# Output-projection stage reordered so that one loaded weight block serves several token quarters: step order, weight staging, operand preparation and per-quarter bookkeeping

A Trainium2 kernel in Tile, reviewed for correctness before it was run.

## The reference

~~~python
import jax, jax.numpy as jnp
from jax import lax
import numpy as np
D_MODEL = 1024
BATCH = 1
SEQ = 2048
DEPTH = 1
PLE_DIM = 256
MIX_WIDTH = D_MODEL
GDN_WIDTH = MIX_WIDTH // 2
HGRN_WIDTH = MIX_WIDTH - GDN_WIDTH
HEAD_DIM = 128
GDN_HEADS = GDN_WIDTH // HEAD_DIM
HGRN_HEADS = HGRN_WIDTH // HEAD_DIM
CONV_WIDTH = 4
GDN_CHUNK = 64
HGRN_CHUNK = 16
D_FF = 4 * D_MODEL
EPS = 1e-6
OFF_GDN_QKV = 0
OFF_GDN_Z = OFF_GDN_QKV + 3 * GDN_WIDTH
OFF_GDN_A = OFF_GDN_Z + GDN_WIDTH
OFF_GDN_B = OFF_GDN_A + GDN_HEADS
OFF_HG_F = OFF_GDN_B + GDN_HEADS
OFF_HG_I = OFF_HG_F + HGRN_WIDTH
OFF_HG_Q = OFF_HG_I + HGRN_WIDTH
OFF_HG_G = OFF_HG_Q + HGRN_WIDTH
IN_COLS = OFF_HG_G + HGRN_WIDTH
kernel_name = 'hymba_gdn_hgrn2_sandwich_ple'
def rms_norm(x, w):
    xf = x.astype(jnp.float32)
    xf = xf * lax.rsqrt(jnp.mean(xf * xf, axis=-1, keepdims=True) + EPS)
    return (xf * w.astype(jnp.float32)).astype(x.dtype)
def gated_head_norm(o, w, z):
    o = o * lax.rsqrt(jnp.mean(o * o, axis=-1, keepdims=True) + EPS)
    return o * w.astype(jnp.float32) * jax.nn.silu(z)
def l2norm(t):
    return t * lax.rsqrt(jnp.sum(t * t, axis=-1, keepdims=True) + EPS)
def causal_depthwise_conv(x, w):
    k_w = w.shape[0]
    xp = jnp.pad(x, ((0, 0), (k_w - 1, 0), (0, 0)))
    return lax.conv_general_dilated(xp, w[:, None, :], window_strides=(1,), padding='VALID',
                                    dimension_numbers=('NWC', 'WIO', 'NWC'),
                                    feature_group_count=x.shape[-1])
def gated_delta_rule_chunked(q, k, v, g, beta):
    bsz, t_len, nh, dk = q.shape
    dv = v.shape[-1]
    c = GDN_CHUNK
    n = t_len // c
    q = q * (dk ** -0.5)
    q, k, v = (t.transpose(0, 2, 1, 3).reshape(bsz, nh, n, c, t.shape[-1]) for t in (q, k, v))
    g, beta = (t.transpose(0, 2, 1).reshape(bsz, nh, n, c) for t in (g, beta))
    gc = jnp.cumsum(g, axis=-1)
    causal = jnp.tril(jnp.ones((c, c), bool))
    strict = jnp.tril(jnp.ones((c, c), bool), -1)
    decay = jnp.exp(jnp.where(causal, gc[..., :, None] - gc[..., None, :], -jnp.inf))
    k_beta = k * beta[..., None]
    v_beta = v * beta[..., None]
    lmat = jnp.einsum('bhncd,bhnsd->bhncs', k_beta, k) * decay
    a_mat = jnp.eye(c, dtype=jnp.float32) + jnp.where(strict, lmat, 0.0)
    solve = lambda rhs: lax.linalg.triangular_solve(a_mat, rhs, left_side=True, lower=True,
                                                    unit_diagonal=True)
    u = solve(v_beta)
    w = solve(k_beta * jnp.exp(gc)[..., None])
    qk = jnp.einsum('bhncd,bhnsd->bhncs', q, k) * decay
    qg = q * jnp.exp(gc)[..., None]
    k_tail = k * jnp.exp(gc[..., -1:] - gc)[..., None]
    chunk_decay = jnp.exp(gc[..., -1])
    xs = tuple(jnp.moveaxis(t, 2, 0) for t in (u, w, qk, qg, k_tail, chunk_decay))
    def step(s, inp):
        u_n, w_n, qk_n, qg_n, kt_n, cd_n = inp
        v_new = u_n - jnp.einsum('bhcd,bhde->bhce', w_n, s)
        o = jnp.einsum('bhcd,bhde->bhce', qg_n, s) + jnp.einsum('bhcs,bhse->bhce', qk_n, v_new)
        s = s * cd_n[..., None, None] + jnp.einsum('bhcd,bhce->bhde', kt_n, v_new)
        return s, o
    s0 = jnp.zeros((bsz, nh, dk, dv), jnp.float32)
    _, o = lax.scan(step, s0, xs)
    return o.transpose(1, 0, 3, 2, 4).reshape(bsz, t_len, nh, dv)
def hgrn2_chunked(q, k, v, log_f):
    bsz, t_len, nh, dk = q.shape
    dv = v.shape[-1]
    c = HGRN_CHUNK
    n = t_len // c
    to_chunks = lambda t: jnp.moveaxis(t.reshape(bsz, n, c, nh, t.shape[-1]), 1, 0)
    bc = jnp.cumsum(to_chunks(log_f), axis=2)
    causal = jnp.tril(jnp.ones((c, c), bool))[None, :, :, None, None]
    def step(s, inp):
        q_n, k_n, v_n, b_n = inp
        pair = jnp.exp(jnp.where(causal, b_n[:, :, None] - b_n[:, None, :], -jnp.inf))
        att = jnp.einsum('bihd,bjhd,bijhd->bhij', q_n, k_n, pair)
        o = jnp.einsum('bhij,bjhe->bihe', att, v_n) + jnp.einsum('bihd,bhde->bihe', q_n * jnp.exp(b_n), s)
        b_last = b_n[:, -1]
        s = s * jnp.exp(b_last)[..., None] + jnp.einsum('bjhd,bjhe->bhde',
                                                         k_n * jnp.exp(b_last[:, None] - b_n), v_n)
        return s, o
    s0 = jnp.zeros((bsz, nh, dk, dv), jnp.float32)
    _, o = lax.scan(step, s0, (to_chunks(q), to_chunks(k), to_chunks(v), bc))
    return jnp.moveaxis(o, 0, 1).reshape(bsz, t_len, nh, dv)
def setup_inputs(seed: int = 0) -> dict:
    key = jax.random.key(seed)
    ks = jax.random.split(key, 20)
    f32 = jnp.float32
    nrm = lambda k, shape, scale: scale * jax.random.normal(k, shape, f32)
    gain = lambda k, shape: 1.0 + 0.02 * jax.random.normal(k, shape, f32)
    return {
        'x': jax.random.normal(ks[0], (BATCH, SEQ, D_MODEL), f32),
        'p': jax.random.normal(ks[1], (DEPTH, BATCH, SEQ, PLE_DIM), f32),
        'pre_mix_norm': gain(ks[2], (DEPTH, D_MODEL)),
        'w_in': nrm(ks[3], (DEPTH, D_MODEL, IN_COLS), D_MODEL ** -0.5),
        'gdn_conv': nrm(ks[4], (DEPTH, CONV_WIDTH, 3 * GDN_WIDTH), CONV_WIDTH ** -0.5),
        'gdn_a_log': jnp.log(jax.random.uniform(ks[5], (DEPTH, GDN_HEADS), f32, 1.0, 16.0)),
        'gdn_dt_bias': nrm(ks[6], (DEPTH, GDN_HEADS), 0.1),
        'gdn_norm': gain(ks[7], (DEPTH, HEAD_DIM)),
        'hgrn_lb_logits': nrm(ks[8], (DEPTH, HGRN_WIDTH), 1.0),
        'hgrn_norm': gain(ks[9], (DEPTH, HEAD_DIM)),
        'w_out': nrm(ks[10], (DEPTH, MIX_WIDTH, D_MODEL), MIX_WIDTH ** -0.5),
        'post_mix_norm': gain(ks[11], (DEPTH, D_MODEL)),
        'pre_mlp_norm': gain(ks[12], (DEPTH, D_MODEL)),
        'w_mlp_up': nrm(ks[13], (DEPTH, D_MODEL, D_FF), D_MODEL ** -0.5),
        'w_mlp_down': nrm(ks[14], (DEPTH, D_FF, D_MODEL), D_FF ** -0.5),
        'post_mlp_norm': gain(ks[15], (DEPTH, D_MODEL)),
        'w_ple_proj': nrm(ks[16], (DEPTH, PLE_DIM, D_MODEL), PLE_DIM ** -0.5),
        'ple_norm': gain(ks[17], (DEPTH, D_MODEL)),
        'w_ple_gate': nrm(ks[18], (DEPTH, D_MODEL, D_MODEL), D_MODEL ** -0.5),
    }
def reference(x, p, pre_mix_norm, w_in, gdn_conv, gdn_a_log, gdn_dt_bias, gdn_norm,
              hgrn_lb_logits, hgrn_norm, w_out, post_mix_norm, pre_mlp_norm, w_mlp_up,
              w_mlp_down, post_mlp_norm, w_ple_proj, ple_norm, w_ple_gate):
    f32 = jnp.float32
    bsz, t_len, _ = x.shape
    lb_cum = jnp.cumsum(jax.nn.softmax(hgrn_lb_logits.astype(f32), axis=0), axis=0)
    lower_bounds = lb_cum - lb_cum[0:1]
    h = x
    for i in range(DEPTH):
        hn = rms_norm(h, pre_mix_norm[i])
        proj = jnp.einsum('btd,dc->btc', hn, w_in[i]).astype(f32)
        qkv = proj[..., OFF_GDN_QKV:OFF_GDN_Z]
        z_gdn = proj[..., OFF_GDN_Z:OFF_GDN_A].reshape(bsz, t_len, GDN_HEADS, HEAD_DIM)
        a_gdn = proj[..., OFF_GDN_A:OFF_GDN_B]
        b_gdn = proj[..., OFF_GDN_B:OFF_HG_F]
        f_pre = proj[..., OFF_HG_F:OFF_HG_I].reshape(bsz, t_len, HGRN_HEADS, HEAD_DIM)
        i_hg = proj[..., OFF_HG_I:OFF_HG_Q].reshape(bsz, t_len, HGRN_HEADS, HEAD_DIM)
        q_hg = proj[..., OFF_HG_Q:OFF_HG_G].reshape(bsz, t_len, HGRN_HEADS, HEAD_DIM)
        g_hg = proj[..., OFF_HG_G:IN_COLS].reshape(bsz, t_len, HGRN_HEADS, HEAD_DIM)
        qkv = jax.nn.silu(causal_depthwise_conv(qkv, gdn_conv[i].astype(f32)))
        q_a, k_a, v_a = jnp.split(qkv, 3, axis=-1)
        q_a = l2norm(q_a.reshape(bsz, t_len, GDN_HEADS, HEAD_DIM))
        k_a = l2norm(k_a.reshape(bsz, t_len, GDN_HEADS, HEAD_DIM))
        v_a = v_a.reshape(bsz, t_len, GDN_HEADS, HEAD_DIM)
        beta = jax.nn.sigmoid(b_gdn)
        g_dec = -jnp.exp(gdn_a_log[i].astype(f32)) * jax.nn.softplus(a_gdn + gdn_dt_bias[i].astype(f32))
        o_a = gated_delta_rule_chunked(q_a, k_a, v_a, g_dec, beta)
        o_a = gated_head_norm(o_a, gdn_norm[i], z_gdn)
        lb = lower_bounds[i].reshape(HGRN_HEADS, HEAD_DIM)
        log_f = jnp.logaddexp(jax.nn.log_sigmoid(f_pre), jnp.log(lb) + jax.nn.log_sigmoid(-f_pre))
        k_b = (1.0 - lb) * jax.nn.sigmoid(-f_pre)
        o_b = hgrn2_chunked(jax.nn.silu(q_hg), k_b, i_hg, log_f)
        o_b = gated_head_norm(o_b, hgrn_norm[i], g_hg)
        mix = jnp.concatenate([o_a.reshape(bsz, t_len, GDN_WIDTH),
                               o_b.reshape(bsz, t_len, HGRN_WIDTH)], axis=-1).astype(h.dtype)
        mix_out = jnp.einsum('btc,cd->btd', mix, w_out[i])
        h = h + rms_norm(mix_out, post_mix_norm[i])
        u = jnp.einsum('btd,df->btf', rms_norm(h, pre_mlp_norm[i]), w_mlp_up[i])
        y = jnp.einsum('btf,fd->btd', jnp.square(jax.nn.relu(u)), w_mlp_down[i])
        h = h + rms_norm(y, post_mlp_norm[i])
        e = rms_norm(jnp.einsum('bte,ed->btd', p[i], w_ple_proj[i]), ple_norm[i])
        gate = jax.nn.sigmoid(jnp.einsum('btd,de->bte', h, w_ple_gate[i]))
        h = h + e * gate
    return h
_drawn_inputs = setup_inputs
def setup_inputs(seed=0):
    import zlib
    import numpy as np
    out = dict(_drawn_inputs(seed))
    spreads = {}
    factors = {'gdn_a_log': 4.188,
     'gdn_dt_bias': 8.0,
     'gdn_norm': 21.2,
     'hgrn_norm': 15.867,
     'post_mix_norm': 10.544,
     'pre_mlp_norm': 14.339,
     'post_mlp_norm': 18.501,
     'ple_norm': 36.394}
    for name, (base, spread) in spreads.items():
        noise = np.random.default_rng([zlib.crc32(name.encode()), seed]).standard_normal(out[name].shape)
        drawn = base * np.exp(spread * noise) if base else spread * noise
        out[name] = __import__('jax').numpy.asarray(drawn.astype(out[name].dtype))
    for name, factor in factors.items():
        out[name] = (out[name] * factor).astype(out[name].dtype)
    return out
~~~

## The kernel before

This version passed the check below.

Parts that the change does not touch are left out, as marked.

~~~python
from contextlib import ExitStack
from functools import partial
import numpy as np
import concourse.bass as bass
import concourse.tile as tile
from concourse import mybir
from concourse._compat import with_exitstack
F32 = mybir.dt.float32
F32R = mybir.dt.float32r
BF16 = mybir.dt.bfloat16
U32 = mybir.dt.uint32
AF = mybir.ActivationFunctionType
ALU = mybir.AluOpType
AX = mybir.AxisListType
PSUM = bass.MemoryType.PSUM
DRAM = bass.MemoryType.DRAM
P = 128
T = 2048
D = 1024
KD = D // P
QT = 512
NQ = T // QT
NC = QT // P
FF = 4096
PLE = 256
EPS = 1e-6
LEVELS = (1, 2, 4, 8, 16, 32, 64)
SB = 32
NB = P // SB
GR = P // (NC * NB)
GC = SB // GR
R_PREMIX, R_POSTMIX, R_PREMLP, R_POSTMLP, R_PLE = 0, 8, 16, 24, 32
R_GNORM, R_HNORM, R_LB, R_CONV = 40, 41, 42, 46
N_ROWS = R_CONV + 48
C_IDENT, C_NEG, C_UNIT, C_MASK = 0, 1, 3, 4
N_CONST = C_MASK + len(LEVELS)
OUT_STEPS = (1, 5) + tuple(range(7, 20)) + (20, 26)
MLP_STEPS = (1, 5) + tuple(range(7, 25, 2))
AMID_STEPS = (1, 5) + tuple(range(12, 39, 3))
A_STEPS = ((3, 6, 7, 8, 9, 10, 12, 14) + tuple(range(16, 24)) + (24, 26, 28, 30, 32, 34, 36)
           + tuple(o for c in range(38, 54, 4) for o in (c, c + 1.5, c + 2.5))
           + (53, 55, 57, 59, 60, 61, 63, 64))
I_STEPS = (22,)
B_STEPS = (24, 26, 28, 30, 32, 34, 36, 38, 40, 42, 44, 45, 46, 48, 50, 52, 53, 54, 56, 57)
A_AHEAD = (-8, -6)
A_FIRST = (3, 7, 8, 8, 9, 10, 12, 14) + tuple(range(16, 24)) + (24, 26, 29, 32, 34, 36, 37)
A_LAST = (A_STEPS[:16] + (24, 25, 27, 28, 29, 30, 31) + tuple(range(32, 44))
          + (44, 46, 48, 49, 50, 51, 53, 54))
B_LAST = tuple(range(24, 34)) + (35, 36, 37, 39, 41, 42, 43, 44, 46, 47)
LAST = 44
def constants():
# ... lines 52 to 57 left out
    c[:, C_UNIT] = (i % SB == GC * (j % GR) + i // SB)
    for n, s in enumerate(LEVELS):
        if s == 1:
            m = j // 2 == i % (P // 2)
# ... lines 62 to 66 left out
def trunk(ctx, tc, x, xT, pT, vecs, w_in, w_ab, gdn_a_log, gdn_dt_bias, w_out, w_up, w_down,
          w_ple, w_gate, consts, out):
    nc = tc.nc
    V, S, G, PE = nc.vector, nc.scalar, nc.gpsimd, nc.tensor
    cp = ctx.enter_context(tc.tile_pool(name="cp", bufs=1))
    ra = ctx.enter_context(tc.tile_pool(name="ra", bufs=10))
    wctx = ctx.enter_context(ExitStack())
    wp = wctx.enter_context(tc.tile_pool(name="wp", bufs=3, side="right"))
    st = ctx.enter_context(tc.tile_pool(name="st", bufs=2))
    sm = ctx.enter_context(tc.tile_pool(name="sm", bufs=3))
    dr = ctx.enter_context(tc.tile_pool(name="dr", bufs=1, space=DRAM))
    pm = ctx.enter_context(tc.tile_pool(name="pm", bufs=2, space=PSUM))
    pp = ctx.enter_context(tc.tile_pool(name="pp", bufs=4, space=PSUM))
    ph = pp
    po = ctx.enter_context(tc.tile_pool(name="po", bufs=2, space=PSUM))
    def bank(name, pool=None):
        return (pool or pm).tile([P, QT], F32, tag="ps", name=name)
    def blk(c):
        return slice(c * P, (c + 1) * P)
    mixers = ctx.enter_context(ExitStack())
    cm = mixers.enter_context(tc.tile_pool(name="cm", bufs=1))
    cst = cm.tile([P, N_CONST, P], F32, name="cst")
    rows = cp.tile([N_ROWS, P], F32, name="rows")
    dec = cp.tile([4, 2], F32, name="dec")
    ident = cst[:, C_IDENT, :]
    negm = cst[:, C_NEG : C_NEG + 2, :]
    unit = cst[:, C_UNIT, :].rearrange("p (g i) -> p g i", i=SB)
    mask = [cst[:, C_MASK + n, : P if n else P // 2] for n in range(len(LEVELS))]
    cols = cp.tile([P, N_ROWS], F32, name="cols")
    ple_w = cp.tile([P, KD], F32, name="ple_w")
# ... lines 97 to 99 left out
    bounds = cp.tile([P, 5, 4], F32, name="bounds")
    lb, lb1, ha, hna, hb = (bounds[:, i] for i in range(5))
    nexpa = cp.tile([4, 1], F32, name="nexpa")
# ... lines 103 to 117 left out
    mhalf = cp.tile([P, NC], F32, name="mhalf")
    V.memset(mhalf, -0.5)
    one = cm.tile([P, P], F32, name="one")
    ones = cp.tile([P, P], F32R, name="ones")
    V.memset(one, 1.0)
    V.tensor_copy(ones, one)
    def rsqrt(v):
        G.tensor_tensor(v, v, mhalf, ALU.pow)
    def split(t, eng, raw):
        S.activation(t[:, 0], raw, AF.Copy)
        eng.tensor_tensor(t[:, 1], raw, t[:, 0], ALU.subtract)
    def weights(name, src, k=KD):
        w = wp.tile([P, 2, k, P], F32R, tag="whl", name=f"w_{name}")
        raw = wp.tile([P, k, P], F32, tag="raw", name=f"raw_{name}", bufs=2)
        nc.sync.dma_start(raw, src)
        split(w, G, raw)
        return w
    cached, sumd = {}, {}
    def keep(key, w):
        c = dr.tile([P, 2 * KD * P], F32, name=f"cache_{key}")
        nc.sync.dma_start(c, w.bitcast(F32).rearrange("p h k n -> p (h k n)"))
        cached[key] = c
    def reload(key, name):
        w = wp.tile([P, 2, KD, P], F32R, tag="whl", name=f"w_{name}")
        nc.sync.dma_start(w.bitcast(F32).rearrange("p h k n -> p (h k n)"), cached[key])
        return w
    def gemm(ps, terms):
        n = len(terms)
        for i, (a, b) in enumerate(terms):
            PE.matmul(ps, a, b, start=i == 0, stop=i == n - 1)
    def project(ps, w, xt):
        terms = []
        for k, xk in enumerate(xt):
            terms += [(w[:, 0, k, :], xk[:, 0, :]), (w[:, 0, k, :], xk[:, 1, :]), (w[:, 1, k, :], xk[:, 0, :])]
        gemm(ps, terms)
    def operand(pool, src, name, scale=None, rsb=None, raw=None, stage=None):
        if raw is None:
            raw = stage.tile([P, QT], F32, tag="ld", name=f"raw_{name}", bufs=2)
            nc.sync.dma_start(raw, src)
        if scale is not None:
            V.scalar_tensor_tensor(raw, raw, scale, rsb, ALU.mult, ALU.mult)
        t = pool.tile([P, 2, QT], F32R, tag="ring", name=name)
        split(t, V, raw)
        return t
    def plain(t):
# ... lines 163 to 167 left out
    def squares(acc, src, k, name, eng=V):
        if acc is None:
            acc = st.tile([P, QT], F32, tag="acc", name=f"acc_{name}", bufs=3)
            S.activation(acc, src, AF.Square)
        else:
            turns[0] += 1
            if pair[0] and turns[0] % 2:
                sq = st.tile([P, QT], F32, tag="late", name=f"sq_{name}_{k}")
            else:
                sq = st.tile([P, QT], F32, tag="sq", name=f"sq_{name}_{k}", bufs=1)
# ... lines 178 to 180 left out
    def spread(m, name):
        rd = dr.tile([1, QT], F32, name=f"rd_{name}")
        nc.sync.dma_start(rd.rearrange("o (p n) -> (o p) n", n=NC), m)
        return rd
    def spread_load(rd, name, pool=None, tag="rsb", bufs=2):
        rsb = (pool or st).tile([P, QT], F32, tag=tag, name=f"rsb_{name}", bufs=bufs)
        nc.sync.dma_start(rsb, rd.broadcast_to([P, QT]))
        return rsb
    def row_norm(acc, scale, eps, name):
# ... lines 190 to 192 left out
        return out[0]
    def tok(q):
        return slice(q * QT, (q + 1) * QT)
    mixd = [[dr.tile([P, QT], F32, name=f"mixd{q}_{k}") for k in range(KD)] for q in range(NQ)]
    h1d = [[dr.tile([P, QT], F32, name=f"h1d{q}_{k}") for k in range(KD)] for q in range(NQ)]
    h2d = [[dr.tile([P, QT], F32, name=f"h2d{q}_{k}") for k in range(KD)] for q in range(NQ)]
    ed = [[dr.tile([P, QT], F32, name=f"ed{q}_{k}") for k in range(KD)] for q in range(NQ)]
    ple_r = [None] * NQ
    def norm_steps(acc, scale, eps, name, done, pool=None):
        hl = st.tile([P, 2, QT], F32R, tag="hl", name=f"hl_{name}", bufs=1)
        split(hl, V, acc)
        yield
        ps = bank(f"nrm_{name}", pool or pp)
        PE.matmul(ps, ones, hl[:, 0, :], start=True, stop=False)
        PE.matmul(ps, ones, hl[:, 1, :], start=False, stop=True)
        row = acc[0:1, :]
        S.activation(row, ps[0:1, :], AF.Copy)
        sd = dr.tile([1, QT], F32, name=f"sd_{name}")
        nc.sync.dma_start(sd, row)
        yield
        m = sm.tile([P, NC], F32, tag="m", name=f"m_{name}")
# ... lines 214 to 218 left out
        rd = dr.tile([1, QT], F32, name=f"rd_{name}")
        nc.sync.dma_start(rd.rearrange("o (p n) -> (o p) n", n=NC), m)
        done(rd)
    def stage_ple(i, name):
        raw = wp.tile([P, KD, P], F32, tag="raw", name=f"raw_{name}", bufs=2)
        nc.sync.dma_start(raw.rearrange("p (d k) n -> p d k n", k=2),
                          w_ple[4 * i : 4 * i + 4].rearrange("d p k n -> p d k n"))
        def ready(eng):
            w = wp.tile([P, 2, KD, P], F32R, tag="whl", name=f"w_{name}")
            for half in range(2):
                sl = slice(half * KD // 2, (half + 1) * KD // 2)
                split(w[:, :, sl], eng, raw[:, sl])
            return w
        return ready
    def embed_tile(q, d, w, pt, accs, pool, bufs):
        ps = bank(f"mme_{q}_{d}")
        project(ps, w[:, :, 2 * (d % 4) : 2 * (d % 4) + 2], pt)
        e = pool.tile([P, QT], F32, tag="ld", name=f"e{q}_{d}", bufs=bufs)
        S.activation(e, ps, AF.Copy)
        accs[q] = squares(accs[q], ps, d, f"e{q}")
        return lambda: nc.sync.dma_start(ed[q][d], e)
    ctx.enter_context(tc.manual_schedule(engines={mybir.EngineType.PE}))
    x_r, xts, accs = {}, {0: []}, {0: None, 1: None}
    turn, second = [0], []
    def next_pool():
        turn[0] += 1
        return ra if (turn[0] - 1) % 28 < 10 else second[0]
    xin = {}
    def mix_operands(q):
        xin[q] = []
        for k in range(KD):
            t = next_pool().tile([P, 2, QT], F32R, tag="ring", name=f"mixT{q}_{k}")
            nc.sync.dma_start(plain(t), mixd[q][k])
            split_in_place(t)
            xin[q].append(t)
            yield
    order = [(q, d) for q in range(NQ) for d in range(KD)]
    staged_out, ready, RAW = {}, {}, 3
    def stage_out(j):
        if j < len(order) and order[j][0] < RAW:
            raw = wp.tile([P, KD, P], F32, tag="raw", name=f"raw_out{j}", bufs=2)
            nc.sync.dma_start(raw, w_out[order[j][1]])
            staged_out[j] = raw
    def ready_out(j):
        if j >= len(order):
            return
        if j not in staged_out:
            ready[j] = reload(f"out{order[j][1]}", f"out{j}")
            return
        ready[j] = wp.tile([P, 2, KD, P], F32R, tag="whl", name=f"w_out{j}")
        split(ready[j], V, staged_out.pop(j))
        if order[j][0] == 0:
            keep(f"out{order[j][1]}", ready[j])
    clock, agenda = [0], {}
    def tick():
        for gen in agenda.pop(clock[0], ()):
            next(gen, None)
        clock[0] += 1
    def half():
        for gen in agenda.pop(clock[0] - 0.5, ()):
            next(gen, None)
    with ExitStack() as ectx:
        es = ectx.enter_context(tc.tile_pool(name="es", bufs=1))
        with tc.manual_schedule(engines={mybir.EngineType.SP, mybir.EngineType.Activation, mybir.EngineType.DVE}):
            ple0 = stage_ple(0, "plea0")
            praw = [es.tile([P, 2, QT], F32, name=f"praw{q}") for q in range(2)]
            nc.sync.dma_start(praw[0], pT[:, tok(0)].rearrange("(k p) t -> p k t", p=P))
            rows4 = x[tok(0), :].rearrange("(p c) d -> p c d", c=NC)
            xs = es.tile([P, NC, D], F32, name="xs")
            for c in range(0, NC, 2):
# ... lines 289 to 292 left out
            nc.sync.dma_start(dec[:, 1:2], gdn_dt_bias.rearrange("o h -> h o"))
            nc.sync.dma_start(praw[1], pT[:, tok(1)].rearrange("(k p) t -> p k t", p=P))
            ple1 = stage_ple(1, "plea1")
            xraw = es.tile([P, KD, QT], F32, name="xraw")
            def load_xraw(ks):
                for k in ks:
                    nc.sync.dma_start(xraw[:, k : k + 2],
                                      xT[k * P : (k + 2) * P, tok(0)].rearrange("(k p) t -> p k t", p=P))
            load_xraw((0, 2))
            ple = [ple0(V), None]
            pts = [[operand(ra, None, f"pT{q}_{k}", raw=praw[q][:, k]) for k in range(2)] for q in range(1)]
            ss = sm.tile([P, NC], F32, tag="ss", name="ss_x0")
# ... lines 305 to 327 left out
            def put_x():
                k = len(xts[0])
                xts[0].append(operand(ra, None, f"xt0_{k}", raw=xraw[:, k]))
            for d, q in [(d, 1) for d in range(4)] + [(d, q) for d in range(4, KD) for q in range(2)]:
                stores.append(embed_tile(q, d, ple[d // 4], pts[q], accs, es, 9))
                stores.pop(0)()
                if done:
                    scale_x(len(done) - 1)
                if len(done) > 4:
                    put_x()
                done.append(d)
            while len(xts[0]) < KD:
                put_x()
            for f in stores:
                f()
    with mixers as mctx:
        mp = mctx.enter_context(tc.tile_pool(name="mp", bufs=1))
        m2 = mctx.enter_context(tc.tile_pool(name="m2", bufs=2))
        def flat(t):
            return t.rearrange("p a b -> p (a b)")
        def mt(name, tag, bufs=1, shape=(P, NC, P)):
            return mp.tile(list(shape), F32, tag=tag, name=name, bufs=bufs)
        hist = mp.tile([P, 12, 3], F32, name="hist")
        bound = mp.tile([P, 12, 3], F32, name="bound")
        V.memset(bound, 0.0)
        um = {lev: mp.tile([P, NC // 2, P], F32, name=f"um{lev}") for lev in (5, 6)}
        part = {lev: mp.tile([P, NC // 2, P], F32, name=f"part{lev}") for lev in (5, 6)}
        xt_full = mp.tile([P, NC, P], F32, name="xt_full")
# ... lines 356 to 358 left out
        for h in range(8):
            s0 = mp.tile([P, P], F32, tag=f"S{h}", name=f"S{h}_0", bufs=2)
            G.memset(s0, 0.0)
            state[h] = s0
        def x_scale(q):
            ss2 = sm.tile([P, 2, NC], F32, tag="ss2", name=f"ss2_x{q}")
            rows4 = x[tok(q), :].rearrange("(p c) d -> p c d", c=NC)
            halves, loaded = [(c, a) for c in range(NC) for a in range(2)], []
            for i in range(len(halves) + 1):
                if i < len(halves):
                    c, a = halves[i]
                    t = m2.tile([P, QT], F32, tag="ld", name=f"xs{q}_{c}_{a}", bufs=2)
                    nc.sync.dma_start(t, rows4[:, c, a * QT : (a + 1) * QT])
                    loaded.append(t)
                if i:
                    c, a = halves[i - 1]
                    t = loaded.pop(0)
                    S.activation(t, t, AF.Square, accum_out=ss2[:, a, c : c + 1])
                yield
            ss = sm.tile([P, NC], F32, tag="ss", name=f"ss_x{q}")
# ... lines 379 to 383 left out
        def stage(name, src, k=KD):
            raw = wp.tile([P, k, P], F32, tag="raw", name=f"raw_{name}", bufs=2)
            nc.sync.dma_start(raw, src)
            def ready():
                w = wp.tile([P, 2, k, P], F32R, tag="whl", name=f"w_{name}")
                split(w, V, raw)
                return w
            return ready
        def decays(ps, q):
            gb = mt(f"gb_{q}", "gb", 1, (36, QT))
            sp = m2.tile([4, QT], F32, tag="tmp", name=f"sp_{q}")
            se = m2.tile([4, QT], F32, tag="th", name=f"se_{q}")
# ... lines 396 to 404 left out
            for c in range(NC):
                V.tensor_tensor_scan(gb[0:4, blk(c)], one[0:4, :], sp[:, blk(c)], 0.0, ALU.mult, ALU.add)
            gd = dr.tile([4, QT], F32, name=f"gd{q}")
            decay[q] = [gd, None]
# ... lines 409 to 415 left out
            for c in range(NC):
                PE.transpose(ps[:, c * 36 : (c + 1) * 36], back[:, blk(c // 2)] if c % 2 else gb[:, blk(c)],
                             ident[:36, :36])
            gcol = sm.tile([P, NC, 36], F32, tag="gcol", name=f"gcol_{q}", bufs=2)
# ... lines 420 to 422 left out
        def boundary():
            w = cols[:, R_CONV : R_CONV + 36].rearrange("p (t j) -> p t j", t=3)
            V.tensor_tensor(bound, hist, w[:, 0, :, None].broadcast_to([P, 12, 3]), ALU.mult)
            for tap, n in ((1, 2), (2, 1)):
                t = sm.tile([P, 12, n], F32, tag="bt", name=f"bt{tap}", bufs=1)
                V.tensor_tensor(t, hist[:, :, tap:], w[:, tap, :, None].broadcast_to([P, 12, n]), ALU.mult)
                V.tensor_tensor(bound[:, :, :n], bound[:, :, :n], t, ALU.add)
        def conv_silu(ps, j, name, tag, bufs, back):
            acc = m2.tile([P, QT], F32, tag="tmp", name=f"acc_{name}")
# ... lines 432 to 437 left out
            y = m2.tile([P, QT], F32, tag=tag, name=f"y_{name}", bufs=bufs)
# ... lines 439 to 454 left out
        def turned(src, name, pool=None):
            ps = bank(f"t_{name}", pool)
            for c in range(NC):
                PE.transpose(ps[:, blk(c)], src[:, blk(c)], ident)
            return ps
        def gate(ps, name):
            zt = m2.tile([P, QT], F32, tag="zt", name=f"zt_{name}", bufs=4)
            S.activation(zt, ps, AF.Silu)
            return zt
        def finish(q, h, pso, zt, extra, eps, n):
            og = st.tile([P, QT], F32, tag="late", name=f"og_{n}")
            sq = st.tile([P, QT], F32, tag="acc", name=f"osq_{n}", bufs=3)
# ... lines 467 to 481 left out
        def gdn_mixer(q, h, live):
# ... lines 483 to 489 left out
            cd = sm.tile([P, NC], F32, tag="cd", name=f"cd_{n}")
            tail = sm.tile([P, NC], F32, tag="tail", name=f"tail_{n}")
# ... lines 492 to 502 left out
            ssk = sm.tile([P, NC], F32, tag="ssk", name=f"ssk_{n}")
            rk = sm.tile([P, NC], F32, tag="rk", name=f"rk_{n}")
            both_cc = sm.tile([P, 2, NC], F32, tag="cc", name=f"cc_{n}")
            cc, ncc = both_cc[:, 0], both_cc[:, 1]
            inv = sm.tile([P, NC], F32, tag="inv", name=f"inv_{n}")
            psk = turned(kT, f"k{n}", pp)
            ktail = mt(f"kt_{n}", "ktail", 2)
            for c in range(NC):
                junk = m2.tile([P, P], BF16, tag="jk", name=f"jk_{n}_{c}")
# ... lines 512 to 525 left out
            q2 = m2.tile([P, QT], F32, tag="q2", name=f"q2_{n}")
# ... lines 527 to 549 left out
            ud = dr.tile([NC, NB, SB, SB], F32, name=f"ud_{n}")
# ... lines 551 to 579 left out
            xd = dr.tile([NC, NB, SB, SB], F32, name=f"xd_{n}")
# ... lines 581 to 626 left out
            for c in range(NC):
# ... lines 628 to 630 left out
                r = m2.tile([P, P], F32, tag="r", name=f"r_{n}_{c}", bufs=1)
# ... lines 632 to 635 left out
                w = m2.tile([P, P], F32, tag="w", name=f"w_{n}_{c}")
# ... lines 637 to 640 left out
                s2 = mp.tile([P, P], F32, tag=f"S{h}", name=f"S_{n}_{c}", bufs=2)
# ... lines 642 to 659 left out
        def hgrn_mixer(q, h, live):
# ... lines 661 to 680 left out
            for lev, s in enumerate(LEVELS):
# ... lines 682 to 707 left out
                if 2 * s < P:
                    keys = m2.tile([P, QT // 2], F32, tag="keys", name=f"keys_{n}_{lev}")
# ... lines 710 to 724 left out
            s3 = mp.tile([P, NC - 1, P], F32, tag="Sx", name=f"Sx_{n}")
            s = [state[4 + h]] + [s3[:, c] for c in range(NC - 1)]
            s.append(mp.tile([P, P], F32, tag=f"S{4 + h}", name=f"S_{n}", bufs=2))
# ... lines 728 to 752 left out
        def to_f(ps, q, h, g, b):
            n = f"h{q}_{h}"
            th = m2.tile([P, QT], F32, tag="th", name=f"th_{n}")
            fold(th, ps, AF.Tanh, 0.5)
            f = m2.tile([P, QT], F32, tag="f", name=f"f_{n}", bufs=1)
            qk = m2.tile([P, 2, QT], F32, tag="qk", name=f"qk_{n}")
# ... lines 759 to 761 left out
        def to_i(ps, q, h, g, b):
            iT = m2.tile([P, QT], F32, tag="tmp", name=f"iT_h{q}_{h}")
            fold(iT, ps, AF.Copy)
            b["i"] = iT
        def turn_i(q, h, b):
            n = f"h{q}_{h}"
            v = m2.tile([P, NC, P], F32, tag="v", name=f"v_{n}", bufs=2)
# ... lines 769 to 775 left out
        KINDS = ((4, to_k), (0, to_q), (8, to_v), (12, to_z), (16, to_f), (20, to_i), (24, to_hq), (28, to_hg))
# ... lines 777 to 786 left out
        STEPS = SPT = 3
# ... lines 788 to 813 left out
        def load_x(q):
            rsb = spread_load(x_r[q], f"x{q}", m2, "rsx", 1)
            raws = {}
            def load(k):
                raws[k] = m2.tile([P, QT], F32, tag="ld", name=f"raw_xt{q}_{k}", bufs=2)
# ... lines 819 to 821 left out
            def ready(k):
                t = ra.tile([P, 2, QT], F32R, tag="ring", name=f"xt{q}_{k}")
# ... lines 824 to 829 left out
            for k in (2, 4):
                t = wp.tile([P, 2, QT], F32, tag="raw", name=f"raw_xt{q}_{k}", bufs=2)
# ... lines 832 to 846 left out
        def down_sums(g):
            a = [wp.tile([P, 2, QT], F32, tag="raw", name=f"wd{g}_{i}", bufs=2) for i in range(2)]
# ... lines 849 to 858 left out
            for i, names in enumerate((("2", "3"), ("4", "1"))):
                c = dr.tile([P, 2 * QT], F32, name=f"sumd{g}_{i}")
# ... lines 861 to 942 left out
    ctx.enter_context(tc.tile_pool(name="pad", bufs=1)).tile([P, 48], F32, name="pad")
    second.append(ctx.enter_context(tc.tile_pool(name="rb", bufs=18, reuse_waits="tile")))
    f2 = ctx.enter_context(tc.tile_pool(name="f2", bufs=1, reuse_waits="tile"))
    octx = ctx.enter_context(ExitStack())
    tp = octx.enter_context(tc.tile_pool(name="tp", bufs=2, reuse_waits="tile"))
    beat = [0]
    def later(gen, offsets):
        for o in offsets:
            agenda.setdefault(clock[0] + o, []).append(gen)
    def mm(ps, a, b, start, stop):
# ... lines 953 to 955 left out
        PE.matmul(ps, a, b, start=start, stop=stop)
    def product(ps, w, xt, start=True, stop=True):
        terms = []
        for wk, xk in zip(w, xt):
            terms += [(wk[0], xk[:, 0, :]), (wk[0], xk[:, 1, :]), (wk[1], xk[:, 0, :])]
        n = len(terms)
        for i, (a, b) in enumerate(terms):
            mm(ps, a, b, start and i == 0, stop and i == n - 1)
    def columns(*tiles):
        return [(t[:, 0, k, :], t[:, 1, k, :]) for t in tiles for k in range(t.shape[2])]
    def ytile(name):
        return f2.tile([P, QT], F32, tag="y", name=name, bufs=16)
    def late(src, name):
        t = st.tile([P, QT], F32, tag="late", name=name)
        nc.sync.dma_start(t, src)
        return t
    h1_r = [None] * NQ
    def rstd_steps(acc, scale, eps, name, done, pool=None, home=None, wait=False):
        hl = st.tile([P, 2, QT], F32R, tag="hl", name=f"hl_{name}", bufs=1)
        split(hl, V, acc)
        yield
        ps = bank(f"nrm_{name}", pool or pp)
        PE.matmul(ps, ones, hl[:, 0, :], start=True, stop=False)
        PE.matmul(ps, ones, hl[:, 1, :], start=False, stop=True)
        r = home() if home else st.tile([P, QT], F32, tag="rsb", name=f"r_{name}", bufs=2)
        t = st.tile([P, QT], F32, tag="sq", name=f"rr_{name}", bufs=1)
# ... lines 982 to 991 left out
    def row_of(rows, q):
        def store(r):
            rows[q] = dr.tile([1, QT], F32, name=f"row{len(kept_rows)}")
# ... lines 995 to 998 left out
    def residual(q, y_of, rsb, skip, gain, dst, name, sums=None):
# ... lines 1000 to 1002 left out
        for d in range(KD):
# ... lines 1004 to 1010 left out
            put = dst[d], y
            if sums is not None:
                total = squares(total, y, d, f"{sums}{q}")
            xk, y = nxt, ynxt
        yield
        nc.sync.dma_start(*put)
        return total
    def residual_by_dma(q, ys, rsb, skip, gain, dst, name, sums):
        total, lag = None, 5
        for d in range(KD + lag):
            yield
            if d < KD:
                V.scalar_tensor_tensor(ys[d], ys[d], col(gain + d), rsb, ALU.mult, ALU.mult)
                G.dma_start(ys[d], skip(d), accum_op=ALU.add)
            if d >= lag:
                total = squares(total, ys[d - lag], d - lag, f"{sums}{q}")
                nc.sync.dma_start(dst[d - lag], ys[d - lag])
        yield
        return total
    def normed(q, ys, acc, skip, gain, dst, name, sums=None, pool=None):
        rd = []
        yield from rstd_steps(acc, 1.0 / D, EPS, f"{name}{q}", rd.append, pool)
        if name == "o":
            total = yield from residual_by_dma(q, ys, rd[0], skip, gain, dst, name, sums)
        else:
            total = yield from residual(q, lambda d: ys[d], rd[0], skip, gain, dst, name, sums)
        if sums is not None:
            yield from rstd_steps(total, 1.0 / D, EPS, f"{sums}{q}", partial(h1_r.__setitem__, q), pool,
                                  lambda: tp.tile([P, QT], F32, tag="rsn", name=f"rn{q}"))
    o_r = {}
    def passed(q):
        rsb = spread_load(o_r[q], f"po{q}")
        def y_of(d):
            y = ytile(f"yp{q}_{d}")
            nc.sync.dma_start(y, yod[q][d])
            return y
        total = yield from residual(q, y_of, rsb, lambda d: xT[blk(d), tok(q)], R_POSTMIX, h1d[q], "p", "h")
        yield from rstd_steps(total, 1.0 / D, EPS, f"h{q}", row_of(h1_r, q), po, wait=True)
    yod = {q: [dr.tile([P, QT], F32, name=f"yod{q}_{d}") for d in range(KD)] for q in (2, 3)}
    def run(gen):
# ... lines 1051 to 1053 left out
    def moving(half, n, k, raw):
        x = next_pool().tile([P, 2, QT], F32R, tag="ring", name=f"t{n}_{half}_{k}")
        split(x, V, raw)
        tops[half][n].append(x)
    def start_operands(half):
        tops[half] = {n: [] for n in ("11", "3", "1", "2", "21", "4", "22")}
    first_b = {}
    def early_operands():
        start_operands(0)
        for k in range(KD // 2):
            for n, kk in (("11", k), ("21", k + KD // 2)):
                b = first_b[kk] = ytile(f"be_{kk}")
                nc.sync.dma_start(b, h1d[0][kk])
                V.scalar_tensor_tensor(b, b, col(R_PREMLP + kk), h1_r[0], ALU.mult, ALU.mult)
                moving(0, n, k, b)
                yield
    def up_operands(half, rsb):
        qs = (2 * half, 2 * half + 1)
        early = half in tops
        if not early:
            start_operands(half)
        for k in range(KD // 2):
            n = f"{half}_{k}"
            b11, b21, b12, b22, t3, t2, t4 = (once(lambda i=i: ytile(f"b{i}_{n}")) for i in range(7))
            if early:
                b11, b21 = (lambda k=k: first_b[k]), (lambda k=k: first_b[k + KD // 2])
            for b, s, kk in ((b12, 1, k), (b22, 1, k + KD // 2), (b11, 0, k), (b21, 0, k + KD // 2)):
                if early and s == 0:
                    continue
                nc.sync.dma_start(b(), h1d[qs[s]][kk])
                V.scalar_tensor_tensor(b(), b(), col(R_PREMLP + kk), rsb[s], ALU.mult, ALU.mult)
            yield
            if not early:
                moving(half, "11", k, b11())
            V.tensor_tensor(t3(), b22(), b12(), ALU.subtract)
# ... lines 1089 to 1094 left out
            moving(half, "2", k, t2())
            if not early:
                moving(half, "21", k, b21())
            yield
# ... lines 1099 to 1102 left out
    def once(make):
        kept = []
        def get():
            if not kept:
                kept.append(make())
            return kept[0]
        return get
    prep, x = None, {}
    def u_block(n, t, raw):
        x[n] = t
        split(t.rearrange("p h k n -> p h (k n)"), V, raw)
    def two_blocks(*them):
        w = wp.tile([P, 2, KD, P], F32R, tag="whl", name=f"w_u{them[0][0]}")
        halves = [w[:, :, : KD // 2], w[:, :, KD // 2 :]]
        for t, it in zip(halves, them):
            if it:
                u_block(it[0], t, it[1])
        return halves[1]
    pair[0] = True
    for j, (q, d) in enumerate(order):
        if d == 0:
            ys, acc = [], None
            if q < 2:
                later(mix_operands(q + 1), range(2, 18, 2))
            if q == 1:
                later(mix_operands(3), range(17, 25))
        ready_out(j + 2)
        stage_out(j + 3)
        if j == len(order) - 5:
            u_raw = [wp.tile([P, 2, QT], F32, tag="raw", name=f"u_raw{i}", bufs=2) for i in range(2)]
            a1, a2 = w_up[0], w_up[FF // P // 2]
            for t, i, src in ((u_raw[0], 0, a1[:, : KD // 2]), (u_raw[1], 1, a1[:, KD // 2 :]),
                              (u_raw[0], 1, a2[:, : KD // 2]), (u_raw[1], 0, a2[:, KD // 2 :])):
                nc.sync.dma_start(t[:, i].rearrange("p (k n) -> p k n", n=P), src)
        if j == len(order) - 2:
            two_blocks(("11", u_raw[0][:, 0]), ("12", u_raw[1][:, 1]))
        if j == len(order) - 1:
            (a11, a21), (s1, s4) = ((t[:, 0], t[:, 1]) for t in u_raw)
            b22 = two_blocks(("22", s1), None)
            V.tensor_tensor(s1, s1, a21, ALU.add)
            V.tensor_tensor(a21, a11, a21, ALU.subtract)
            V.tensor_tensor(a11, s1, a11, ALU.subtract)
            V.tensor_tensor(s4, s4, a11, ALU.subtract)
            u_block("3", b22, a21)
        if (q, d) == (2, 1):
            early = early_operands()
            later(early, range(0, 2 * KD, 2))
        if prep is None and h1_r[1] is not None:
            run(early)
            prep = up_operands(0, h1_r)
            later(prep, range(0, 24, 1))
        if j in held:
            ps = held.pop(j)
        else:
            ps = bank(f"mmo_{q}_{d}", pp)
            product(ps, columns(ready.pop(j)), xin[q])
        y = ytile(f"yo{q}_{d}") if q < 2 else tp.tile([P, QT], F32, tag="stg", name=f"yo{q}_{d}")
        S.activation(y, ps, AF.Copy)
        acc = squares(acc, ps, d, f"o{q}")
        ys.append(y)
        if q >= 2:
            nc.sync.dma_start(yod[q][d], y)
        if d == KD - 1 and q < 2:
            later(normed(q, ys, acc, lambda d, q=q: xT[blk(d), tok(q)], R_POSTMIX, h1d[q], "o", "h"), OUT_STEPS)
        elif d == KD - 1:
            later(rstd_steps(acc, 1.0 / D, EPS, f"o{q}", row_of(o_r, q), po, wait=True), OUT_STEPS[:2] + (9,))
    u_block("2", two_blocks(("1", s1), None), a11)
    u_block("4", wp.tile([P, 2, KD // 2, P], F32R, tag="raw", name="w_u4", bufs=2), s4)
    run(prep)
    pair[0] = False
    octx.close()
    ctx.enter_context(tc.manual_schedule(engines={mybir.EngineType.SP}))
    bp, blocks = [ctx.enter_context(tc.tile_pool(name="b2", bufs=2, reuse_waits="tile"))], [0]
    def turn_block(shape, dtype, name):
        n, blocks[0] = blocks[0], blocks[0] + 1
        return bp[0 if n % 10 < 2 else 1].tile(shape, dtype, tag="blk", name=name)
    def block(name):
        return turn_block([P, 2, KD // 2, P], F32R, name)
    NG = FF // P // 2
    def up_weights(half, g, x):
# ... lines 1183 to 1190 left out
        def to(k, raw):
            x[k] = block(f"wu{k}_{n}")
            split(x[k].rearrange("p h k n -> p h (k n)"), V, raw)
        to("11", a["11"])
        s1 = ytile(f"s1_{n}")
# ... lines 1196 to 1212 left out
    STRASSEN_DOWN = True
    hidd = {}
    def keep_hidden(half, g, n, t):
        hidd[half, n, g] = dr.tile([P, QT], F32, name=f"hid{n}_{half}_{g}")
        nc.sync.dma_start(hidd[half, n, g], t)
    def down_quadrant(i, j, g):
        return w_down[blk(g + NG * j), i * D // 2 : (i + 1) * D // 2]
    def hidden(half, g, c):
        n = f"{half}_{g}"
        keep_hidden(half, g, "22", c["22"])
        if not STRASSEN_DOWN:
            yield
            keep_hidden(half, g, "12", c["12"])
# ... lines 1226 to 1235 left out
    def up(half, g, x, between, together=False):
# ... lines 1237 to 1244 left out
        seven = (("11", "11"), ("12", "21"), ("2", "2"), ("3", "3"), ("22", "4"), ("1", "1"), ("4", "22"))
        for i, (w, m) in enumerate(seven):
            for gen in between.get(i, ()):
                next(gen, None)
            if i == 2 and stored:
                next(stored.pop(0), None)
            if i in (3, 6):
                k = "11" if i == 3 else "21"
                keep_hidden(half, g, k, c[k])
            if together and i == 2:
                rest = seven[2:]
                sums = [bank(f"u{w}_{n}", pool) for (w, m), pool in zip(rest, pools[2:])]
                for them in ((1, 2), (0, 3, 4)):
                    for k in range(KD // 2):
                        for r in them:
                            w, m = rest[r]
                            product(sums[r], columns(x[w])[k : k + 1], t[m][k : k + 1], k == 0, k == KD // 2 - 1)
            if together and i >= 2:
                ps = sums[i - 2]
            else:
                ps = bank(f"u{w}_{n}", pools[i])
                product(ps, columns(x[w]), t[m])
            if i == 0:
                c["u"] = ytile(f"u_{n}")
                S.activation(c["u"], ps, AF.Copy)
            elif i == 1:
                add("11", "u", ps)
            elif i == 2:
                add("u", "u", ps)
            elif i == 3:
                add("22", "u", ps)
            elif i == 4:
                add("21", "22", ps)
            elif i == 5:
                add("22", "22", ps)
                add("u", "u", ps)
# ... lines 1281 to 1289 left out
    if STRASSEN_DOWN:
        DOWN = (("11", "11"), ("12", "21"), ("2", "2"), ("3", "3"), ("22", "4"), ("1", "1"), ("4", "22"))
    else:
        DOWN = (("11", "11"), ("12", "21"), ("21", "11"), ("22", "21"), ("11", "12"), ("12", "22"), ("21", "12"),
                ("22", "22"))
    ND = len(DOWN) * NG
    LOOK = 3
    ring = {}
    def down_pair(half, j):
# ... lines 1299 to 1302 left out
        a = turn_block([P, 2, QT], F32R, f"da_{half}_{j}")
        if len(wn) == 2:
            raw = ytile(f"dr_{half}_{j}")
            nc.sync.dma_start(raw, down_quadrant(int(wn[0]) - 1, int(wn[1]) - 1, g))
        else:
            raw = plain(a)
# ... lines 1309 to 1311 left out
        nc.sync.dma_start(plain(b), hidd[half, hn, g])
        split(a, V, raw)
        split_in_place(b)
        ring[half, j] = a, b
# ... lines 1316 to 1319 left out
    def down(half, between):
# ... lines 1321 to 1323 left out
        def close(s, tiles):
            for d, t in enumerate(tiles):
                acc[s] = squares(acc[s], t, f"{len(y)}_{d}", f"y{qs[s]}", G)
        def end(s, pool):
            ys = y["11"] + y["21"] if s == 0 else y["12"] + y["22"]
            later(normed(qs[s], ys, acc[s], lambda d, q=qs[s]: h1d[q][d], R_POSTMLP, h2d[qs[s]], "y", pool=pool),
                  MLP_STEPS if s else AMID_STEPS)
        def copies(ps, n):
# ... lines 1332 to 1334 left out
        def sums(ps, n, m):
# ... lines 1336 to 1338 left out
            y[n] = new
        for i, (wn, hn) in enumerate(DOWN):
            first = STRASSEN_DOWN or i % 2 == 0
            final = STRASSEN_DOWN or i % 2 == 1
            if first:
                odd = (i if STRASSEN_DOWN else i // 2) % 2
                ps = [bank(f"d{half}_{i}_{d}", (pm, pm, po, po)[d] if odd else pp) for d in range(4)]
            for g in range(NG):
                j = i * NG + g
                if j == 2:
                    next(stored.pop(0), None)
                for gen in between.get(ND - j, ()):
                    next(gen, None)
                down_pair(half, j + LOOK)
                a, b = ring.pop((half, j))
                for d in range(4):
                    mm(ps[d], a[:, 0, blk(d)], b[:, 0, :], first and g == 0, False)
# ... lines 1356 to 1386 left out
    def gate_operands(q):
        xin[q] = []
        for k in range(KD):
            t = next_pool().tile([P, 2, QT], F32R, tag="ring", name=f"h2T{q}_{k}")
# ... lines 1391 to 1416 left out
    bp.append(ctx.enter_context(tc.tile_pool(name="bp", bufs=8, side="right", reuse_waits="tile")))
# ... lines 1418 to 1516 left out
def kernel(x, p, pre_mix_norm, w_in, gdn_conv, gdn_a_log, gdn_dt_bias, gdn_norm, hgrn_lb_logits,
# ... lines 1518 to 1538 left out
    for name, v in given:
        v = np.ascontiguousarray(v)
        arrays[f"in_{name}_dram"] = v
        args.append(nc.dram_tensor(f"in_{name}_dram", v.shape, mybir.dt.from_np(v.dtype),
                                   kind="ExternalInput").ap())
    args.append(nc.dram_tensor("out_0_dram", (D, T), F32, kind="ExternalOutput").ap())
# ... lines 1545 to 1549 left out
~~~

## The change

The output projection used to walk the quarters one after another and fetch or reload a `w_out` block for each of its 32 steps. The new `OUT_ORDER` interleaves the quarters so that 16 loads are enough, each block serving two products where it can, and the DRAM cache of split blocks is dropped. `ready_at` and `stage_at` derive from the order when a load may take the slot of the load three before it and when its raw copy may be fetched. Mixer operands are prepared earlier, and the square sums and result tiles are kept per quarter so that each quarter's norm starts after its last column.

~~~diff
--- before.py
+++ after.py
@@ -33,8 +33,9 @@
 R_GNORM, R_HNORM, R_LB, R_CONV = 40, 41, 42, 46
 N_ROWS = R_CONV + 48
 C_IDENT, C_NEG, C_UNIT, C_MASK = 0, 1, 3, 4
 N_CONST = C_MASK + len(LEVELS)
+OUT_ORDER = ("00 01 02 03 04 12 13 14 05 06 07 15 16 17 10 11 20 21 30 22 31 23 32 24 33 34 25 26 27 35 36 37")
 OUT_STEPS = (1, 5) + tuple(range(7, 20)) + (20, 26)
 MLP_STEPS = (1, 5) + tuple(range(7, 25, 2))
 AMID_STEPS = (1, 5) + tuple(range(12, 39, 3))
 A_STEPS = ((3, 6, 7, 8, 9, 10, 12, 14) + tuple(range(16, 24)) + (24, 26, 28, 30, 32, 34, 36)
@@ -251,25 +252,22 @@
             nc.sync.dma_start(plain(t), mixd[q][k])
             split_in_place(t)
             xin[q].append(t)
             yield
-    order = [(q, d) for q in range(NQ) for d in range(KD)]
-    staged_out, ready, RAW = {}, {}, 3
-    def stage_out(j):
-        if j < len(order) and order[j][0] < RAW:
-            raw = wp.tile([P, KD, P], F32, tag="raw", name=f"raw_out{j}", bufs=2)
-            nc.sync.dma_start(raw, w_out[order[j][1]])
-            staged_out[j] = raw
-    def ready_out(j):
-        if j >= len(order):
-            return
-        if j not in staged_out:
-            ready[j] = reload(f"out{order[j][1]}", f"out{j}")
-            return
-        ready[j] = wp.tile([P, 2, KD, P], F32R, tag="whl", name=f"w_out{j}")
-        split(ready[j], V, staged_out.pop(j))
-        if order[j][0] == 0:
-            keep(f"out{order[j][1]}", ready[j])
+    order = [(int(s[0]), int(s[1])) for s in OUT_ORDER.split()]
+    load_of = [d if q == 0 or (q == 1 and d >= 2) else KD + d for q, d in order]
+    last_use = {n: j for j, n in enumerate(load_of)}
+    staged_out, ready = {}, {}
+    def ready_at(n):
+        return 0 if n < 3 else last_use[n - 3] + 1
+    def stage_at(n):
+        return 0 if n < 4 else ready_at(n - 2) + 1
+    def stage_out(n):
+        staged_out[n] = wp.tile([P, KD, P], F32, tag="raw", name=f"raw_out{n}", bufs=2)
+        nc.sync.dma_start(staged_out[n], w_out[n % KD])
+    def ready_out(n):
+        ready[n] = wp.tile([P, 2, KD, P], F32R, tag="whl", name=f"w_out{n}")
+        split(ready[n], V, staged_out.pop(n))
     clock, agenda = [0], {}
     def tick():
         for gen in agenda.pop(clock[0], ()):
             next(gen, None)
@@ -1118,17 +1116,21 @@
             if it:
                 u_block(it[0], t, it[1])
         return halves[1]
     pair[0] = True
+    early = None
+    made, square_sums = {q: [None] * KD for q in range(NQ)}, {q: None for q in range(NQ)}
     for j, (q, d) in enumerate(order):
-        if d == 0:
-            ys, acc = [], None
-            if q < 2:
-                later(mix_operands(q + 1), range(2, 18, 2))
-            if q == 1:
-                later(mix_operands(3), range(17, 25))
-        ready_out(j + 2)
-        stage_out(j + 3)
+        if j == 0:
+            later(mix_operands(1), range(0, 8))
+            later(mix_operands(2), range(12, 36, 3))
+            later(mix_operands(3), range(31, 47, 2))
+        for n in range(2, 2 * KD):
+            if ready_at(n) == j:
+                ready_out(n)
+        for n in range(3, 2 * KD):
+            if stage_at(n) == j:
+                stage_out(n)
         if j == len(order) - 5:
             u_raw = [wp.tile([P, 2, QT], F32, tag="raw", name=f"u_raw{i}", bufs=2) for i in range(2)]
             a1, a2 = w_up[0], w_up[FF // P // 2]
             for t, i, src in ((u_raw[0], 0, a1[:, : KD // 2]), (u_raw[1], 1, a1[:, KD // 2 :]),
@@ -1143,9 +1145,9 @@
             V.tensor_tensor(a21, a11, a21, ALU.subtract)
             V.tensor_tensor(a11, s1, a11, ALU.subtract)
             V.tensor_tensor(s4, s4, a11, ALU.subtract)
             u_block("3", b22, a21)
-        if (q, d) == (2, 1):
+        if early is None and h1_r[0] is not None:
             early = early_operands()
             later(early, range(0, 2 * KD, 2))
         if prep is None and h1_r[1] is not None:
             run(early)
@@ -1154,18 +1156,18 @@
         if j in held:
             ps = held.pop(j)
         else:
             ps = bank(f"mmo_{q}_{d}", pp)
-            product(ps, columns(ready.pop(j)), xin[q])
+            product(ps, columns(ready[load_of[j]]), xin[q])
         y = ytile(f"yo{q}_{d}") if q < 2 else tp.tile([P, QT], F32, tag="stg", name=f"yo{q}_{d}")
         S.activation(y, ps, AF.Copy)
-        acc = squares(acc, ps, d, f"o{q}")
-        ys.append(y)
+        acc = square_sums[q] = squares(square_sums[q], ps, d, f"o{q}")
+        made[q][d] = y
         if q >= 2:
             nc.sync.dma_start(yod[q][d], y)
-        if d == KD - 1 and q < 2:
-            later(normed(q, ys, acc, lambda d, q=q: xT[blk(d), tok(q)], R_POSTMIX, h1d[q], "o", "h"), OUT_STEPS)
-        elif d == KD - 1:
+        if all(of != q for of, _ in order[j + 1 :]) and q < 2:
+            later(normed(q, made[q], acc, lambda d, q=q: xT[blk(d), tok(q)], R_POSTMIX, h1d[q], "o", "h"), OUT_STEPS)
+        elif all(of != q for of, _ in order[j + 1 :]):
             later(rstd_steps(acc, 1.0 / D, EPS, f"o{q}", row_of(o_r, q), po, wait=True), OUT_STEPS[:2] + (9,))
     u_block("2", two_blocks(("1", s1), None), a11)
     u_block("4", wp.tile([P, 2, KD // 2, P], F32R, tag="raw", name="w_u4", bufs=2), s4)
     run(prep)
~~~

## The check

The check is the build for the chip, then a run in the instruction-level simulator with its race detector on. The run must end, and the outputs must be finite and agree with the reference within bounds. The ways it can end:

A. it passes
B. a data race: two accesses to the same memory (SBUF, PSUM or DRAM) that nothing orders, a PSUM bank conflict among them
C. a semaphore race: a wait that different increments can meet, or an increment or clear that is not ordered with a wait and can change what the wait sees
D. deadlock or hang: instructions wait on each other for ever, whether the build finds the cycle, the simulator stops, or the run times out
E. NaN or inf turns up in an output or on the way
F. wrong values: finite, but they differ from the reference by more than the check allows
G. a read of memory that was never written or still holds another tile's data, or an access out of bounds
H. the build refuses the kernel: no space, an operand or instruction that the hardware rules do not allow, or a check of the builder such as low-precision accumulation
I. the chip stops the program with an error

## The review, before the run

**Order and index map.** The string has 32 distinct pairs. Quarter 0 ends at j=10, quarter 1 at j=15, quarter 2 at j=28 and quarter 3 at j=31. `load_of` sends q0 and q1 d≥2 to loads 0–7, and the rest to loads 8–15. `w_out[n % KD]` is column block d in every case. `made[q][d]` is indexed by d, so `residual_by_dma` sees the columns in the right order.

**`whl`, 3 slots.** Last uses of loads 0–15 are 0, 1, 5, 6, 7, 11, 12, 13, 18, 20, 22, 24, 25, 29, 30, 31. So `ready_at` for loads 3–15 is 1, 2, 6, 7, 8, 12, 13, 14, 19, 21, 23, 25, 26. First uses are 3, 4, 8, 9, 10, 14, 15, 19, 21, 23, 26, 27, 28, so none is late. The `two_blocks` calls at j=30, at j=31 and after the loop take the slots of loads 13, 14 and 15, last used at 29, 30 and 31.

**`raw`, 2 slots.** Loads 4–15 are staged at 1, 2, 3, 7, 8, 9, 13, 14, 15, 20, 22, 24. Each is staged before it is split, and never more than two are unsplit. Raw 15 is split at 26, before `u_raw` at 27. Load 2 is staged before the loop, as the old `ready_out(j + 2)` at j=0 also needed.

**Operands in time.** The body of `mm` is hidden. The old code needed `h1_r[0]` 26 ticks after j=7 and by j=17, so there are at least three ticks per product. `held` can cover only steps 0 and 1, since only loads 0 and 1 are ready before the loop. If two held steps do not tick:
- `xin[1]` is complete at tick 7, in j=4, and needed at j=5.
- `xin[2]` is complete at tick 33, in j=13, and needed at j=16.
- `xin[3]` is complete at tick 45, in j=17, and needed at j=18.

A short list would silently truncate `zip(w, xt)`, so this place is tight, but it holds.

**Ring.** `mixT3_0` now takes its turn before `mixT2_7`; the lists are separate, so k order survives. The `mixT3` turns that fall back to `ra` start at tick 39, about j=13 or later, after q0 ends at j=10. `up_operands` now asks for `mixT2` slots from j=26 while q2 runs to j=28. Those writes wait for PE. No PE work up to j=31 needs them, so there is no cycle. The old order waited on `mixT3` in the same way.

**`acc`, 3 slots.** First writes are o0 j=0, o1 j=5, h0 j=15, o2 j=16, o3 j=18, h1 j=20. Each reused slot is free: o0 by j=12, o1 by j=17, h0 by j=19. At most three are live.

**`hl`, 1 slot.** Quarter 0's step at offset 20 and quarter 1's at offset 5 fall on the same tick. The split into `hl_h0` is traced just before the matmuls reading `hl_o1`. It only waits for them; `nrm_o1` precedes `nrm_h0` on PE and does not depend on it. The old code had the same inversion, with `hl_o1` at offset 25 before `nrm_h0` at 26. Only PE is scheduled by hand in the loop over `order`.

**`y`, 16 slots.** Sixteen `yo` tiles fill it. q0's tiles are stored by j=17 and `early_operands` starts at j=20. q1's are stored by j=22 and `up_operands` starts at j=25. `h1_r[0]` is set before `h1_r[1]`, so `run(early)` never sees None.

**Least trusted place.** The last step of q2's `rstd_steps` (offset 9 after j=28) now falls on the first tick after the loop, past `octx.close()` and inside the SP manual schedule. Its tiles are in `st`, `po` and `dr`, which stay open. q3 already did this, and q2's and q3's steps do not overlap. `passed(2)` must start after that tick; its schedule is hidden, and a start before the first up product would find no `o_r[2]`.

**Numerics.** Products, splits and term order per bank are unchanged, and nothing reads unwritten memory. Synchronisation is generated by Tile from the same kinds of access.

A 87, B 1, C 0.5, D 5, E 0.5, F 2, G 1, H 2.5, I 0.5

Forecast: A.

## The result

The version passed the check.

## An earlier try

An earlier version of this change deadlocked:

~~~text
DeadlockException: Deadlock detected!
Tile acc_h1_13026 (needed by I-13027, InstActivation from kernel.py::172) is waiting for a slot of tag 'acc' of pool 'st' (bufs=3); all of that tag's slots are held by acc_h0_12826, acc_o2_12874, acc_o3_12978.
Tile sq_h1_5_13117 (needed by I-13118, InstActivation from kernel.py::179) is waiting for a slot of tag 'late' of pool 'st' (bufs=2); all of that tag's slots are held by sq_h1_2_13065, sq_h1_3_13087.
Tile rr_h0_13055 (needed by I-13059, InstActivation from kernel.py::983) is waiting for a slot of tag 'sq' of pool 'st' (bufs=1); all of that tag's slots are held by sq_h1_1_13039.
Tile w_out14_13288 (needed by I-13289, InstActivation from kernel.py::128) is waiting for a slot of tag 'whl' of pool 'wp' (bufs=3); all of that tag's slots are held by w_out11_12981, w_out12_13083, w_out13_13191.
Tile u_raw0_13402 (needed by I-13404, InstDMACopy from kernel.py::1138) is waiting for a slot of tag 'raw' of pool 'wp' (bufs=2); all of that tag's slots are held by raw_out14_13141, raw_out15_13237.
[cut]
~~~

From that version to this one:

~~~diff
--- before.py
+++ after.py
@@ -28,19 +28,19 @@
 SB = 32
 NB = P // SB
 GR = P // (NC * NB)
 GC = SB // GR
 R_PREMIX, R_POSTMIX, R_PREMLP, R_POSTMLP, R_PLE = 0, 8, 16, 24, 32
 R_GNORM, R_HNORM, R_LB, R_CONV = 40, 41, 42, 46
 N_ROWS = R_CONV + 48
 C_IDENT, C_NEG, C_UNIT, C_MASK = 0, 1, 3, 4
 N_CONST = C_MASK + len(LEVELS)
-OUT_ORDER = ("00 01 02 03 04 12 13 14 05 06 15 07 16 17 10 11 20 21 30 22 31 23 32 24 33 34 25 26 27 35 36 37")
+OUT_ORDER = ("00 01 02 03 04 12 13 14 05 06 07 15 16 17 10 11 20 21 30 22 31 23 32 24 33 34 25 26 27 35 36 37")
 OUT_STEPS = (1, 5) + tuple(range(7, 20)) + (20, 26)
 MLP_STEPS = (1, 5) + tuple(range(7, 25, 2))
 AMID_STEPS = (1, 5) + tuple(range(12, 39, 3))
 A_STEPS = ((3, 6, 7, 8, 9, 10, 12, 14) + tuple(range(16, 24)) + (24, 26, 28, 30, 32, 34, 36)
            + tuple(o for c in range(38, 54, 4) for o in (c, c + 1.5, c + 2.5))
            + (53, 55, 57, 59, 60, 61, 63, 64))
 I_STEPS = (22,)
 B_STEPS = (24, 26, 28, 30, 32, 34, 36, 38, 40, 42, 44, 45, 46, 48, 50, 52, 53, 54, 56, 57)
 A_AHEAD = (-8, -6)
~~~

## Why

**The place that decided it: `acc` (3 slots) and `sq` (1 slot) in pool `st`.** The earlier try differs by one move in `OUT_ORDER`. It had `06 15 07`, so quarter 0 ended at j=11; this version has `06 07 15`, so it ends at j=10. Quarter 1 ends at j=15 in both.

The norms of quarters 0 and 1 run on `OUT_STEPS`. With `lag = 5` in `residual_by_dma`, offset 12 makes the first square into `acc_h`, offset 13 makes the second, offset 20 splits the sum into `hl`, and offset 26 does the `nrm_h` matmuls and the `rr_h` tile.

In the try the tile numbers give this code order: `acc_h0`, `acc_o2`, `acc_o3`, `acc_h1`, `sq_h1_1`, `rr_h0`, `sq_h1_2`. Take quarter 0's registration as tick 0. If the quarters are registered x ticks apart, `sq_h1_1` falls at x+13, before tick 26. `sq_h1_2` falls at x+14, at or after tick 26. So x is 12 for four products, which is three ticks per product.

The cycle then reads in order.
- `acc_h1`, at tick 24, needs the slot of the earlier `acc_h0`, because `acc_o2` and `acc_o3` live on.
- `acc_h0` stays held, evidently until the h0 norm steps finish.
- `rr_h0`, at tick 26, needs the only `sq` slot, already held by the earlier `sq_h1_1`.
- `sq_h1_1` is released only after its add into `acc_h1`.

In this version the gap is five products, or 15 ticks. `acc_h1` falls at tick 27 and `sq_h1_1` at 28, both after `rr_h0` at 26. The h0 norm has its `sq` slot before any h1 square asks for one, and `acc_h0` can be freed. `acc_h1` falls one tick after `rr_h0`; `sq_h1_1`, whose place before `rr_h0` closed the cycle in the try, falls two ticks after it.

**`hl`, 1 slot.** Quarter 0's offset 20 and quarter 1's offset 5 now share a tick. In code order `hl_o1` comes first, then the split into `hl_h0`, then the `nrm_o1` matmuls that read `hl_o1`. The `hl_h0` split waits for those matmuls. They need nothing from `hl_h0`, and on PE `nrm_o1` precedes `nrm_h0`, so no cycle closes.

**Operands.** `zip(w, xt)` would silently shorten a product if `xin[q]` were incomplete. If two held steps do not tick, `xin[1]` completes at tick 7 (j=4, used at j=5), `xin[2]` at tick 33 (j=13, used at 16) and `xin[3]` at tick 45 (j=17, used at 18). A range whose last step came after the quarter's first product had begun would shorten that product, and one whose first step did would leave `xin[q]` missing (not run).

**Weight slots.** `return 0 if n < 3 else last_use[n - 3] + 1` traces a load only after the last product of the load whose slot it takes. Every load is ready by its first use. Dropping the `+ 1` would call for the load before that product, and for load 3 before its raw copy is staged (not run).

**Per-quarter state.** `square_sums[q]` and `made[q][d]` replace the single `acc` and `ys`, which interleaved quarters would have mixed. `made` is indexed by d, so the out-of-order columns of quarter 1 still meet the right gain and residual.

**Not settled.** The printed lines do not show which access keeps `acc_h0` alive past its split at offset 20; the hidden tail of `rstd_steps` most likely contains it or leads to it. The message is cut. The `late`, `whl` and `raw` waiters in it look downstream of this cycle, but no run with the cycle alone removed by other means is shown.

## On a chip

The build's slot check does not depend on the machine, but the pass says nothing of whether 16 loads are faster than cached reloads. The accumulating `G.dma_start(ys[d], skip(d), accum_op=ALU.add)` needs a completion wait before any other access of those bytes, as the Trainium skill's DMA page states; Tile generates that wait, and no chip run is shown.

## The review in hindsight

The forecast was right. The step that came nearest to what decided it was the `acc` line: "Each reused slot is free: o0 by j=12, o1 by j=17, h0 by j=19", set against h1 first written at j=20. In the earlier try `acc_h1` waited for the slot of `acc_h0`, and the cycle closed through the `sq` slot.

The line counted in whole steps, so it hid that the two events are one tick apart (26 against 27). The real flaw is that the review never walked the single `sq` slot, although `rr_h0` and `sq_h1_1` share it and their code order closes the cycle in the try. The lines `tag="sq", ... bufs=1` in `squares` and in `rstd_steps` show the sharing. The place named as least trusted, the q2 step after the loop, was not where the earlier try failed.

## What to carry to other kernels

When a reorder shifts two interleaved generators against each other, lay their steps out on one clock and list the first writes of every tag they share, in code order. A slot cycle can close through two tags: one tile holds a scratch slot while its accumulator waits for a slot that only the other generator's scratch use can free. Count in the finest unit the schedule uses; in the two versions above, one moved step decided whether `sq_h1_1` fell one tick before `rr_h0`, a deadlock, or two ticks after it.
